# A change to a kernel

A Trainium2 kernel in raw Bass. Each change is traced through the code before it is run; then its result is given, and at the end why.

## The inputs

From the reference program:

~~~python
D_MODEL = 1024
BATCH = 1
SEQ = 256
DEPTH = 2
DN_HEADS = 8
DN_HEAD_DIM = 128
DN_WIDTH = DN_HEADS * DN_HEAD_DIM
DN_CONV = 4
DN_CHUNK = 64
SWA_Q_HEADS = 16
SWA_KV_HEADS = 2
SWA_HEAD_DIM = 64
SWA_GROUP = SWA_Q_HEADS // SWA_KV_HEADS
SWA_WIDTH = SWA_Q_HEADS * SWA_HEAD_DIM
SWA_KV_WIDTH = SWA_KV_HEADS * SWA_HEAD_DIM
WINDOW = 128
SWA_BLOCK = 128
ROPE_THETA = 500000.0
ROPE_DIM = SWA_HEAD_DIM // 4
D_FF = 2816
FFN_CONV = 3
EPS = 1e-6
IN_SIZES = (3 * DN_WIDTH, DN_WIDTH, DN_HEADS, DN_HEADS, SWA_WIDTH, SWA_KV_WIDTH, SWA_KV_WIDTH, D_MODEL, D_MODEL)
IN_TOTAL = 4 * DN_WIDTH + 2 * DN_HEADS + SWA_WIDTH + 2 * SWA_KV_WIDTH + 2 * D_MODEL
ATT_HEADS = 8
ATT_HEAD_DIM = 64
ATT_WIDTH = ATT_HEADS * ATT_HEAD_DIM
IDX_HEADS = 4
IDX_DIM = 64
TOPK_MAX = 256
Q_BLOCK = 128
M_HEADS = 4
M_HEAD_DIM = 128
M_WIDTH = M_HEADS * M_HEAD_DIM
CHUNK = 128
CONV_K = 4
ROPE_THETA_2 = 10000.0
_drawn_inputs = setup_inputs
def setup_inputs(seed=0):
    out = dict(first_inputs(seed))
    for name, value in second_inputs(seed + 1).items():
        if name != "x":
            out[name + "_2"] = value
    return out
def setup_inputs(seed=0):
    import zlib
    import numpy as np
    out = dict(_drawn_inputs(seed))
    spreads = {}
    factors = {'norm_mix': 2.865,
     'dn_norm': 3.683,
     'swa_q_norm': 8.0,
     'swa_k_norm': 8.0,
     'ffn_conv_b': 3.102,
     'ffn1_norm_2': 4.249,
     'mix_norm_2': 2.928,
     'conv_b_2': 25.696,
     'q_norm_2': 8.0,
     'k_norm_2': 8.0,
     'm_norm_2': 6.422,
     'ffn2_norm_2': 6.161}
    for name, (base, spread) in spreads.items():
        noise = np.random.default_rng([zlib.crc32(name.encode()), seed]).standard_normal(out[name].shape)
        drawn = base * np.exp(spread * noise) if base else spread * noise
        out[name] = jnp.asarray(drawn.astype(out[name].dtype))
    for name, factor in factors.items():
        out[name] = (out[name] * factor).astype(out[name].dtype)
    return out
~~~

## The kernel

This version passes the check below. Parts that the changes do not touch are left out, as marked.

~~~python
from contextlib import ExitStack
import numpy as np
import concourse.bass as bass
from concourse import mybir
F32 = mybir.dt.float32
I32 = mybir.dt.int32
F32R = mybir.dt.float32r
ALU = mybir.AluOpType
ACT = mybir.ActivationFunctionType
AXX = mybir.AxisListType.X
P = 128
T = 256
# ... lines 13 to 29 left out
BLOCK = 16
# ... lines 31 to 37 left out
COL_EPS, COL_QS, COL_INV, COL_HPI, COL_ONE, COL_KS, COL_LOW, COL_HIGH, COL_MLOW, COL_MHIGH = range(10)
# ... lines 39 to 81 left out
V_ROWS = (67, 96, 88, 70)
R_ALOG, R_DTB, R_SINK, R_GB, R_ALL = 0, 16, 32, 64, 80
# ... lines 84 to 87 left out
ROPE = (4, 0, 1, 2, 3)
# ... lines 89 to 136 left out
def build(nc, a, out):
# ... lines 138 to 144 left out
    SI, SPLIT = {}, []
# ... lines 146 to 157 left out
    R = {key: r for r, key in enumerate(k for k in turns if k[0] not in unbanked)}
    with ExitStack() as ctx:
        def sb(name, *shape, dt=F32):
            return ctx.enter_context(nc.sbuf_tensor(name, list(shape), dt))
        bank = [ctx.enter_context(nc.psum_tensor(f"bank{i}", [P, 512], F32)) for i in range(8)]
        L, B = bank[0:2], bank[2:8]
# ... lines 164 to 167 left out
        vcol = sb("vcol", P, 8, P)
        heads = sb("heads", P, R_ALL)
# ... lines 170 to 187 left out
        swq = sb("swq", P, KT, T)
# ... lines 189 to 204 left out
        Y, YT, W = ar(12288, 4, 4, P), ar(14336, 4, 4, P), ar(16384, 4, 4, P)
# ... lines 206 to 257 left out
        posf, ta, tb_, tc_ = (gab[:, i, :] for i in range(4))
# ... lines 259 to 266 left out
        def col(i):
            return K[:, C_COL + i:C_COL + i + 1]
        ident, ones = k(C_IDENT), k(C_ONES)
        def vc(tile, l, row):
            return vcol[:, VT[tile, l], row:row + 1]
# ... lines 272 to 276 left out
        def block_rows(g, q):
            rows_of = slice(32 * q, 32 * q + 32)
            to = gathered[rows_of, :].rearrange("p (c s m) -> p s c m", c=BLOCK, s=2)[:, :, :, 4 * g:4 * g + 4]
            return to, LL[rows_of, g, :, rows_of].rearrange("p j (s c) -> p s c j", s=2)
        def block_place(q):
            rows_of = slice(32 * q, 32 * q + 32)
            to = Y.rearrange("p g j t -> p (g j) t")[rows_of, :, rows_of].rearrange("p m (s r) -> p m s r", s=2)
            return to, spread_turned[rows_of, :].rearrange("p (r s m) -> p m s r", r=BLOCK, s=2)
        def sem(name):
            return ctx.enter_context(nc.semaphore(name))
# ... lines 287 to 295 left out
        mod_summed = sem("mod_summed")
# ... lines 297 to 320 left out
        vector_order = sem("vector_order")
# ... lines 322 to 326 left out
        c_exp = sem("c_exp")
        c_ready = sem("c_ready")
        side_landed = [ctx.enter_context(nc.semaphore(f"side_landed{i}")) for i in range(2)]
# ... lines 330 to 335 stand in the diff
        squares_added = sem("squares_added")
        r_turned = sem("r_turned")
        r_column = sem("r_column")
# ... lines 339 to 347 left out
        chunk_modulated = sem("chunk_modulated")
# ... lines 349 to 357 left out
        y_updated = sem("y_updated")
        y_zeroed = sem("y_zeroed")
        z_done = sem("z_done")
        blocks_gathered = sem("blocks_gathered")
        blocks_inverted = sem("blocks_inverted")
# ... lines 363 to 427 left out
        for n, l, c in xs:
            X0[n, l] = total_x
            x_steps.append([total_x + (u + 1) * c // 4 for u in range(4)])
            total_x += c
        def release(key):
            kind, l, i = key
            if kind == "turn":
                return rope_added, 5 * l + ROPE.index(i) + 1
# ... lines 436 to 445 left out
            if kind in ("swq", "z", "ga", "gb", "vm"):
# ... lines 447 to 520 left out
        def _(sp):
            def load_chunk(q):
                kind, l, i = chunks[q]
                if q >= NS:
# ... lines 525 to 531 left out
                    else:
                        sp.wait_ge(chunk_modulated, n_used)
# ... lines 534 to 594 left out
        def _(pe):
# ... lines 596 to 683 left out
                last.then_inc(norm_sum, 1)
            def special(kind, l, ni):
                n = WIDE if kind == "s1" else T
# ... lines 687 to 692 stand in the diff
                last.then_inc(keys_turned, 1)
            def turn_rinv(ni):
                pe.wait_ge(norm_factor, ni + 1)
# ... lines 696 to 707 left out
            def rope_squares_summed(l, j):
                n = 5 * l + ROPE.index(j)
                pe.wait_ge(rope_squared, n + 1)
                if j == ROPE[0]:
                    pe.wait_ge(in_copied, INC["s1", l, 0])
                else:
                    pe.wait_ge(rope_factor, n)
                mm(B[2][:, :], k(C_BLK), RSQ[j], start=True, stop=True).then_inc(rope_sum, 1)
                cnt["rs"] += 1
            def rope_turn(l, j):
                at = ROPE.index(j)
                pe.wait_ge(rope_normed, 5 * l + at + 1)
                if at >= early_turns:
                    pe.wait_ge(*release(PREV["turn", l, j]))
                    to = L[R["turn", l, j] % 2]
                else:
                    to = B[4]
                    if at:
                        pe.wait_ge(rope_added, 5 * l + at)
                    else:
                        pe.wait_ge(d_x, l + 1)
                src = swq[:, 2 * j:2 * j + 2, :] if j < 4 else kd[:, :, :]
                mm(to[:, :], k(C_PERM1), src, start=True, stop=True).then_inc(rope_turned, 1)
                cnt["rn"] += 1
                cnt["rp"] += 1
# ... lines 733 to 742 left out
            def scores(lot, g_of, first=0, past=4):
                for h4 in range(first, past):
# ... lines 745 to 749 left out
                    mm(b[:, 0:P], swq[lo:lo + 64, hh // 2, 0:P], kk[:, 0:P], start=True, stop=True)
                    mm(b[:, P:3 * P], swq[lo:lo + 64, hh // 2, P:T], kk, start=True, stop=True).then_inc(scores_done, 1)
# ... lines 752 to 861 left out
            def mod_reduce(l, g):
# ... lines 863 to 868 left out
                last.then_inc(mod_summed, 1)
# ... lines 870 to 876 left out
            def weigh_ring(c):
                q = Q["ada", 0, c]
                pe.wait_ge(w_landed[q % NS], landed[q])
                weigh_start(c, slot(q)[:, 0:2 * D].rearrange("p (t n) -> p t n", t=KT), chunk_weighed)
            def reduce_start(g, made):
                r = R["adr", 0, g]
                for c in made:
# ... lines 884 to 890 stand in the diff
            for u, b in enumerate((B[3], B[4], B[5], B[2])):
                for m in range(2):
# ... lines 893 to 906 stand in the diff
                tr(B[v // 4][:, (v % 4) * P:(v % 4) * P + n], rowst[0:n, v, :], ident[0:n, 0:n])
# ... lines 908 to 916 stand in the diff
                    linear3(("qkv", l, i), h_high, h_low)
                    if i == 0:
                        turn_keys(l)
                for i in range(4):
                    linear3(("swq", l, i), h_high, h_low)
                    if i == 2:
                        mod_reduce(l, 2)
                    for n in (8 * l + 2 * i, 8 * l + 2 * i + 1):
                        pe.wait_ge(head_squared, n + 1)
# ... lines 926 to 944 stand in the diff
                pe.wait_ge(d_gcc, l + 1)
                def prepared(g):
                    c, h0, b = g // 2, 4 * (g % 2), 3 * (g % 2)
# ... lines 948 to 973 left out
                def turned_back(k_, g):
                    n = 12 * l + 4 * k_ + g
                    pe.wait_ge(y_updated, 16 * l + 4 + (4 * (k_ - 1) + g + 1 if k_ else 0))
# ... lines 977 to 985 left out
                def offdiag_times(k_, g):
                    n = 12 * l + 4 * k_ + g
                    pe.wait_ge(y_updated, 16 * l + 4 + (4 * (k_ - 1) + g + 1 if k_ else 0))
# ... lines 989 to 996 left out
                def inverse_times(k_, g):
# ... lines 998 to 1000 left out
                    if k_ or g >= 2:
                        pe.wait_ge(y_updated, 16 * l + 4 + 4 * k_ + g - 1)
# ... lines 1003 to 1011 left out
                rope_turn(l, 2)
# ... lines 1013 to 1016 left out
                rope_turn(l, 3)
# ... lines 1018 to 1034 left out
                for hh in range(2):
                    pe.wait_ge(y_updated, last_level + hh + 1)
# ... lines 1037 to 1039 left out
                for hh in range(2):
                    pe.wait_ge(y_updated, last_level + 3 + hh)
# ... lines 1042 to 1085 left out
            for l in range(LAYERS):
# ... lines 1087 to 1116 left out
                def index(hh):
# ... lines 1118 to 1122 left out
                    mm(b[:, P:3 * P], swq[lo:lo + 64, 4 + hh // 2, P:T], kk, start=True, stop=True).then_inc(index_done, 1)
# ... lines 1124 to 1180 left out
        def _(dve):
            v = nc.vector
            count = [0]
            def then(*ins):
                for i in ins:
                    i.then_inc(v_chain, 1)
                count[0] += len(ins)
                dve.wait_ge(v_chain, count[0])
            made = [0]
            def split(upto):
                while made[0] < min(upto, len(SPLIT)):
                    n = made[0]
                    q = Q[SPLIT[n]]
                    dve.wait_ge(chunk_rounded, n + 1)
                    high, low = halves(n)
                    v.tensor_tensor(low, wide(q), high.bitcast(F32), ALU.subtract).then_inc(chunk_split, 1)
                    made[0] += 1
            def modulate(n):
# ... lines 1199 to 1208 left out
                for t in range(1, KT):
# ... lines 1210 to 1212 left out
                    else:
                        ins.then_inc(chunk_modulated, 1)
            def modulation(l, g):
                n, va = GROUPS.index((l, g)), VT[0, l]
                dve.wait_ge(mod_summed, n + 1)
                cols = modc[:, KT * g:KT * g + KT]
                v.tensor_tensor(cols, L[R["adr", l, g] % 2][:, 0:KT], vcol[:, va, KT * g:KT * g + KT], ALU.add).then_inc(mod_ready, 1)
# ... lines 1220 to 1223 left out
            def scale(ni, cols, shift):
                dve.wait_ge(x_done, x_steps[ni][3])
                dve.wait_ge(norm_factor, ni + 1)
                for t in range(KT + 1):
# ... lines 1228 to 1230 left out
                    if t >= 1:
                        dve.wait_ge(h_rounded, KT * ni + t)
                        v.scalar_tensor_tensor(out=h_low[:, t - 1, :], in0=tmp[:, t - 1, :], scalar=modc[:, shift + t - 1:shift + t],
                                               in1=h_high[:, t - 1, :].bitcast(F32), op0=ALU.add, op1=ALU.subtract).then_inc(norm_ready, 1)
# ... lines 1235 to 1245 left out
            def add_squares(ni):
                dve.wait_ge(squares_ready, 4 * ni + 4)
                then(v.tensor_tensor(SQ[:, 0:4, :], SQ[:, 0:4, :], SQ[:, 4:8, :], ALU.add))
                v.tensor_tensor(SQ[:, 0:2, :], SQ[:, 0:2, :], SQ[:, 2:4, :], ALU.add).then_inc(squares_added, 1)
# ... lines 1250 to 1254 left out
            def half_step(u, kc, l, fi):
                pair_ready(kc, l, fi, u)
                xx = x[:, 2 * u:2 * u + 2, :]
                v.scalar_tensor_tensor(out=xx, in0=B[u][:, :].rearrange("p (m t) -> p m t", m=2), scalar=0.5, in1=xx,
                                           op0=ALU.mult, op1=ALU.add).then_inc(x_done, 1)
# ... lines 1260 to 1283 left out
            def rope(pieces, cos, sin, factors, temp, between=None, halfway=None):
# ... lines 1285 to 1296 left out
                for j, (src, _, _) in enumerate(pieces):
# ... lines 1298 to 1305 left out
                    v.tensor_tensor(src, src, rt, ALU.add).then_inc(rope_added, 1)
# ... lines 1307 to 1316 left out
            def masked(store, lot, mask, sink, third=None):
# ... lines 1318 to 1322 left out
                for h4 in range(4):
# ... lines 1324 to 1327 left out
                    v.scalar_tensor_tensor(out=rows[:, h4, :], in0=B[n % 3][:, 0:384], scalar=0.125, in1=mask,
                                               op0=ALU.mult, op1=ALU.add).then_inc(rows_masked, 1)
# ... lines 1330 to 1338 left out
                if sink is not None:
                    then(last)
                    last = v.tensor_tensor(sm2(14 + buf, 4), nm, sk, ALU.add)
                last.then_inc(rows_max, 1)
            def normalised(store, lot, sink):
# ... lines 1344 to 1348 left out
                if sink is not None:
                    then(v.tensor_tensor(rs, rs, sm(14 + buf, 8), ALU.add))
# ... lines 1351 to 1354 left out
            def attention_gated(l, last_copies):
                mask, sink = K[:, C_SWA:C_SWA + 384], heads[:, R_SINK + 16 * l:R_SINK + 16 * l + 16]
# ... lines 1357 to 1417 left out
            v.tensor_tensor(ccol[:, :], ccol[:, :], modc[:, 0:KT], ALU.mult).then_inc(c_ready, 1)
            dve.wait_ge(c_ready, 1)
# ... lines 1420 to 1423 left out
            modulate(1)
            modulate(2)
            dve.wait_ge(inputs_landed, 16 * N_IN)
# ... lines 1427 to 1443 stand in the diff
                then(v.scalar_tensor_tensor(out=ta, in0=tb_, scalar=-6.28125, in1=ta, op0=ALU.mult, op1=ALU.add))
                then(v.scalar_tensor_tensor(out=ta, in0=tb_, scalar=-(2 * np.pi - 6.28125), in1=ta, op0=ALU.mult, op1=ALU.add))
                then(v.tensor_scalar(ta, ta, 3.1415925, -3.1415925, ALU.min, ALU.max))
                v.scalar_tensor_tensor(out=tc_, in0=ta, scalar=-1.0, in1=ta, op0=ALU.mult, op1=ALU.max).then_inc(start_v, 1)
                dve.wait_ge(start_a, 1)
# ... lines 1449 to 1458 stand in the diff
                    angles()
                dve.wait_ge(chunk_multiplied, M["s1", l, 0] + 1)
                dve.wait_ge(keys_staged, l + 1)
                dtb = heads[:, R_DTB + 8 * l:R_DTB + 8 * l + 8]
                then(*[v.tensor_tensor(sm2(1, 8)[:, tt], B[4 + tt][:, 256:264], dtb, ALU.add) for tt in range(2)])
                v.scalar_tensor_tensor(out=sm(2), in0=sm(1), scalar=-1.0, in1=sm(1), op0=ALU.mult, op1=ALU.min).then_inc(d_x, 1)
                vb = VT[1, l]
                for i in range(12):
                    split(SI["qkv", l, i] + 3)
                    conv(("qkv", l, i), 12 * l + i, lambda tap, m: vcol[:, vb, 24 * tap + 2 * i + m:24 * tap + 2 * i + m + 1])
                dve.wait_ge(d_e, l + 1)
                then(v.scalar_tensor_tensor(out=sm(3), in0=sm(1), scalar=0.0, in1=sm(3), op0=ALU.max, op1=ALU.add),
# ... lines 1471 to 1473 left out
                rope_piece = lambda j: swq[:, 2 * j:2 * j + 2, :] if j < 4 else kd[:, :, :]
                halves_of = lambda ap: ap.rearrange("p (m t) -> p m t", m=2)
                def rope_norm(j):
                    dve.wait_ge(rope_factor, 5 * l + ROPE.index(j) + 1)
# ... lines 1478 to 1480 left out
                def rope_turned_in(j):
                    at = ROPE.index(j)
                    dve.wait_ge(rope_turned, 5 * l + at + 1)
                    turned_bank = L[R["turn", l, j] % 2] if at >= early_turns else B[4]
                    then(v.tensor_tensor(halves_of(rtmp), halves_of(turned_bank[:, :]), over(sinr[:, :], 2), ALU.mult),
                         v.tensor_tensor(rope_piece(j), rope_piece(j), over(cosr[:, :], 2), ALU.mult))
# ... lines 1487 to 1497 stand in the diff
                rope_norm(0)
                rope_turned_in(4)
                split(SI["swq", l, 3] + 3)
# ... lines 1501 to 1509 left out
                def exponents(g):
# ... lines 1511 to 1517 left out
                    if c == 0:
                        ins.append(v.tensor_tensor(kc[:, h0:h0 + 4], gb_[:, :, P - 1], gcc[:, 0, h0:h0 + 4], ALU.subtract))
                    then(*ins)
                    then(v.tensor_tensor(tu, tl, over(k(C_MU), 4), ALU.add))
# ... lines 1522 to 1535 left out
                def invert_blocks():
# ... lines 1537 to 1539 left out
                    then(v.tensor_scalar(inverse, ct[:, :, 1, :], col(COL_MHIGH), None, ALU.mult))
                    then(v.scalar_tensor_tensor(out=inverse, in0=ct[:, :, 0, :], scalar=col(COL_MLOW), in1=inverse, op0=ALU.mult, op1=ALU.add))
                    v.memset(ar(10752, BLOCK * BLOCK)[:, 0:BLOCK * BLOCK:BLOCK + 1], 1.0).then_inc(v_chain, 1)
                    count[0] += 1
                    for j in range(1, BLOCK - 1):
# ... lines 1545 to 1548 left out
                        then(v.tensor_tensor(inverse[:, 0:j, j + 1:BLOCK], inverse[:, 0:j, j + 1:BLOCK], part, ALU.add))
                    wide_rows = spread.rearrange("p (r h c) -> p r h c", r=BLOCK, h=2)
                    by_row = inverse.rearrange("p c r -> p r c")
                    then(v.tensor_scalar(wide_rows[:, :, 0, :], by_row, col(COL_LOW), None, ALU.mult),
                         v.tensor_scalar(wide_rows[:, :, 1, :], by_row, col(COL_HIGH), None, ALU.mult))
# ... lines 1554 to 1560 stand in the diff
                    if k_ < 2:
                        v.tensor_tensor(W[:, g, :, :], f4(B[g % 2][:, :]), over(k(C_LV + k_ * P), 4), ALU.mult).then_inc(w_copied, 1)
                    else:
                        v.tensor_copy(W[0:64, g, :, 0:64], f4(B[g % 2][0:64, 0:256])).then_inc(w_copied, 1)
                def subtracted(k_, g):
                    dve.wait_ge(yinv_done, 12 * l + 4 * k_ + g + 1)
                    b_ = B[2 + 2 * (g % 2)]
                    if k_ < 2:
                        v.tensor_tensor(Y[:, g, :, :], Y[:, g, :, :], f4(b_[:, :]), ALU.subtract).then_inc(y_updated, 1)
                    else:
                        v.tensor_tensor(Y[0:64, g, :, 64:P], Y[0:64, g, :, 64:P], f4(b_[0:64, 0:256]), ALU.subtract).then_inc(y_updated, 1)
# ... lines 1572 to 1616 left out
                for i in range(4):
# ... lines 1618 to 1623 left out
                    v.tensor_tensor(mrg[:, 2 * i:2 * i + 2, :], mrg[:, 2 * i:2 * i + 2, :], y2, ALU.add).then_inc(merged, 1)
# ... lines 1625 to 1627 left out
                for i in range(4):
# ... lines 1629 to 1631 left out
                    for m in range(2):
                        t = 2 * i + m
                        v.scalar_tensor_tensor(out=x[:, t, :], in0=LV[R[key] % 2][:, m, :], scalar=modc[:, 16 + t:17 + t],
                                                   in1=x[:, t, :], op0=ALU.mult, op1=ALU.add).then_inc(x_done, 1)
# ... lines 1636 to 1639 left out
                for i in range(FP):
# ... lines 1641 to 1646 left out
                    causal_taps(LV[R["ua", l, i] % 2], fb.rearrange("p (m t) -> p m t", m=2), 3,
                                lambda tap, m: vcol[:, vf, FT * tap + 2 * i + m:FT * tap + 2 * i + m + 1],
                                lambda m: vcol[:, vf, 66 + 2 * i + m:67 + 2 * i + m], fconv_done)
# ... lines 1650 to 1658 left out
                def gated_step(u, l=l):
                    pair_ready("ud", l, l, u)
                    for t in (2 * u, 2 * u + 1):
                        v.scalar_tensor_tensor(out=x[:, t, :], in0=B[t // 2][:, (t % 2) * T:(t % 2) * T + T], scalar=modc[:, 40 + t:41 + t],
                                                   in1=x[:, t, :], op0=ALU.mult, op1=ALU.add).then_inc(x_done, 1)
# ... lines 1664 to 1666 left out
                else:
                    into_norm(4, gated_step, lambda t: vcol[:, VT[3, 0], t:t + 1])
            for l in range(LAYERS):
                ni, vd = 4 + 3 * l, VT[3, l]
                gated_ffn("g1", "u1", "d1", l, 2 + 2 * l)
                into_norm(ni + 1, lambda u: half_step(u, "d1", l, 2 + 2 * l), lambda t: vcol[:, vd, 8 + t:9 + t])
# ... lines 1673 to 1678 left out
                gb0 = heads[:, R_GB + 8 * l:R_GB + 8 * l + 8]
                ins = [v.memset(vaug[:, :, :, 128:129], 1.0)]
                for tt in range(2):
                    r, b = rcol[:, tt:tt + 1], B[4 + tt]
                    ins += [v.scalar_tensor_tensor(out=sm2(1, 4)[:, tt], in0=b[:, 248:252], scalar=r, in1=gb0[:, 0:4], op0=ALU.mult, op1=ALU.add),
# ... lines 1684 to 1687 left out
                for n, (kind, i, t0) in enumerate((("aq", 0, 0), ("aq", 1, 2), ("qi", 0, 4))):
                    dve.wait_ge(chunk_multiplied, M[kind, l, i] + 1)
                    v.tensor_tensor(swq[:, t0:t0 + 2, :], LV[R[kind, l, i] % 2], over(rinv[:, :], 2), ALU.mult).then_inc(q_scaled, 1)
                    split(SI[kind, l, i] + 3)
                    if n == 1:
                        dve.wait_ge(m_l, l + 1)
                        then(v.tensor_scalar(sm(6, 8), sm(2, 8), -1.0, 0.0, ALU.mult, ALU.max))
                        v.tensor_tensor(sm(0, 8), sm(6, 8), sm(4, 8), ALU.add).then_inc(m_gates, 1)
# ... lines 1696 to 1698 left out
                v.tensor_tensor(sm(18, 8), sm(1, 8), sm(19, 8), ALU.add).then_inc(m_columns, 1)
# ... lines 1700 to 1716 left out
                def index(hh):
                    dve.wait_ge(index_read, 4 * l + hh + 1)
                    ins = []
                    for c, cols in ((0, slice(0, P)), (1, slice(P, 3 * P))):
                        src, w = IT[:, hh % 2, cols], wi[:, c, hh:hh + 1]
                        if hh:
                            ins.append(v.scalar_tensor_tensor(out=IX[:, cols], in0=src, scalar=w, in1=IX[:, cols], op0=ALU.mult, op1=ALU.add))
                        else:
                            ins.append(v.tensor_scalar(IX[:, cols], src, w, None, ALU.mult))
# ... lines 1726 to 1734 left out
                for i in range(4):
# ... lines 1736 to 1738 left out
                    conv(("qk", l, i), 24 + 4 * l + i, lambda tap, m: vcol[:, vd, 24 + 8 * tap + 2 * i + m:25 + 8 * tap + 2 * i + m])
# ... lines 1740 to 1742 left out
                    if i == 1:
                        then(v.tensor_tensor(IW, IX, K[:, C_CAUS:C_CAUS + 384], ALU.add))
# ... lines 1745 to 1748 left out
                then(v.tensor_tensor(IM, IM, K[:, C_CAUS:C_CAUS + 384], ALU.add))
# ... lines 1750 to 1753 left out
                then(*[v.scalar_tensor_tensor(out=mS[:, c, :, :], in0=f4(B[3 + c][:, :]), scalar=float(P) ** -0.5, in1=mT[:, c, :, :],
# ... lines 1755 to 1757 left out
                v.scalar_tensor_tensor(out=mKX, in0=f4(B[5][:, :]), scalar=float(P) ** -0.5, in1=bcast(ca, P), op0=ALU.mult, op1=ALU.mult).then_inc(m_kx, 1)
# ... lines 1759 to 1776 left out
                v.tensor_reduce(sm(27, 8), f8(mX), AXX, ALU.add).then_inc(m_w, 1)
# ... lines 1778 to 1797 left out
                def out_step(i):
# ... lines 1799 to 1802 left out
                    v.tensor_tensor(xx, xx, LV[R[key] % 2], ALU.add).then_inc(x_done, 1)
                into_norm(ni + 2, out_step, lambda t: vcol[:, vd, 16 + t:17 + t])
                gated_ffn("g2", "u2", "d2", l, 3 + 2 * l)
                if l + 1 < LAYERS:
                    into_norm(7, lambda u: half_step(u, "d2", l, 3 + 2 * l), lambda t: vcol[:, VT[3, 1], t:t + 1])
# ... lines 1808 to 1811 left out
        def _(act):
            a_ = nc.scalar.activation
            count = [0]
            def then(*ins):
                for i in ins:
                    i.then_inc(a_chain, 1)
                count[0] += len(ins)
                act.wait_ge(a_chain, count[0])
            def rsqrt(dst, src, scale, bias, name):
                then(a_(dst, src, ACT.Ln, bias=col(COL_EPS), scale=scale))
                a_(dst, dst, ACT.Exp, bias=bias, scale=-0.5).then_inc(name, 1)
            made = [0]
            def split(upto):
                while made[0] < min(upto, len(SPLIT)):
                    n = made[0]
                    q = Q[SPLIT[n]]
                    act.wait_ge(w_landed[q % NS], landed[q])
                    if n >= 2:
                        act.wait_ge(chunk_multiplied, M[SPLIT[n - 2]] + 1)
                    a_(halves(n)[0], wide(q), ACT.Copy).then_inc(chunk_rounded, 1)
                    made[0] += 1
# ... lines 1833 to 1835 left out
            def norm(ni, shift, ahead, behind=0, made_squares=0):
                nc.scalar.preload_act_table_set("natural_log_exp_and_others")
                for u in range(made_squares, 4):
                    norm_squares(ni, u)
# ... lines 1840 to 1845 stand in the diff
                    a_(h_high[:, t, :], tmp[:, t, :], ACT.Identity, bias=modc[:, shift + t:shift + t + 1], scale=1.0).then_inc(h_rounded, 1)
            def norm_later(ni, cols, ahead, updates=None):
                nc.scalar.preload_act_table_set("natural_log_exp_and_others")
# ... lines 1849 to 1899 left out
            def copy_turned(store):
# ... lines 1901 to 1904 left out
                a_(store[1][n % 2], B[3 + n % 2][:, 0:384], ACT.Copy).then_inc(probs_copied, 1)
                turned[0] += 1
            def round_pair(store):
# ... lines 1908 to 1910 left out
                a_(high[pair % len(high)], banks[pair % len(banks)][:, 0:T], ACT.Copy).then_inc(pair_rounded, 1)
                pairs[0] += 1
            def gate_out(l, c):
# ... lines 1914 to 1917 left out
                a_(buf[:, 2 * i:2 * i + 2, :], LV[R[key] % 2], ACT.Copy).then_inc(in_copied, 1)
            def attention_gated(l):
# ... lines 1920 to 1928 left out
                for lot in range(4):
# ... lines 1930 to 1941 left out
                    else:
                        factor(3)
                        for i in range(4):
                            act.wait_ge(out_normed, 4 * l + i + 1)
                            a_(oH[:, 2 * i:2 * i + 2, :], oT[:, 2 * i:2 * i + 2, :], ACT.Copy).then_inc(out_rounded, 1)
# ... lines 1947 to 1950 left out
            def round_hidden(kb, kc, l, fi, i):
# ... lines 1952 to 1955 left out
                a_(hidH[:, i % 3, :], HT[:, i % 2, :], ACT.Copy).then_inc(hid_rounded, 1)
# ... lines 1957 to 1964 left out
            for dst, src in small_loads[8:ACT_LOADS]:
                act.dma_start(dst, src).then_inc(inputs_landed, 16)
            for l in range(LAYERS):
# ... lines 1968 to 1974 stand in the diff
                act.wait_ge(chunk_multiplied, M["s1", l, 0] + 1)
                ins = [a_(ktok[0][:, tt, :, :].rearrange("p g (c n) -> p g c n", c=2),
                          B[4 + tt][:, 0:P].rearrange("p (g n) -> p g n", g=2).unsqueeze(2).to_broadcast([P, 2, 2, 64]), ACT.Copy) for tt in range(2)]
                ins += [a_(vtok[:, tt, :], B[4 + tt][:, P:2 * P], ACT.Copy) for tt in range(2)]
# ... lines 1979 to 1983 left out
                a_(sm(3), sm(3), ACT.Ln, bias=col(COL_ONE), scale=1.0).then_inc(d_e, 1)
                split(SI["qkv", l, 0] + 2)
                act.wait_ge(keys_turned, l + 1)
                a_(kd[:, :, :], B[2][:, :].rearrange("p (g t) -> p g t", g=2), ACT.Copy).then_inc(in_copied, 1)
                vb = VT[1, l]
                for i in range(13):
                    if i < 12:
                        split(SI["qkv", l, i] + 3)
                        first_tap(("qkv", l, i), 12 * l + i, lambda m: vcol[:, vb, 72 + 2 * i + m:73 + 2 * i + m])
                    if l == 0 and i == 0:
                        act.wait_ge(start_v, 3)
                        then(a_(sinr[:, :], ta, ACT.Sin))
                        a_(cosr[:, :], tc_, ACT.Sin, bias=col(COL_HPI), scale=-1.0).then_inc(start_a, 1)
# ... lines 1997 to 1999 left out
                def rope_factor_made(j):
                    act.wait_ge(rope_sum, 5 * l + ROPE.index(j) + 1)
                    rsqrt(RSQ[j], B[2][:, :], 1.0 / 64, 0.0, rope_factor)
                    sums[0] += 1
                def z_out(i):
                    act.wait_ge(chunk_multiplied, M["z", l, i] + 1)
                    a_(zbuf[:, 2 * i:2 * i + 2, :], LV[R["z", l, i] % 2], ACT.Copy).then_inc(in_copied, 1)
                for i in range(4):
                    split(SI["swq", l, i] + 3)
                    act.wait_ge(chunk_multiplied, M["swq", l, i] + 1)
                    a_(swq[:, 2 * i:2 * i + 2, :], LV[R["swq", l, i] % 2], ACT.Copy).then_inc(in_copied, 1)
                    for n in (8 * l + 2 * i, 8 * l + 2 * i + 1):
                        act.wait_ge(head_sum_done, n + 1)
# ... lines 2013 to 2026 stand in the diff
                    tu, tl = TU[:, g % 2, :], TL[:, g % 2, :]
                    then(a_(tu, tu, ACT.Exp))
# ... lines 2029 to 2034 left out
                def gather(g):
                    act.wait_ge(d_rows, 4 * l + g + 1)
                    for q in range(4 if g < 3 else 2):
                        ins = a_(*block_rows(g, q), ACT.Copy)
                    ins.then_inc(blocks_gathered, 1)
                beta, nbe, kc = sm2(4, 8), sm2(7, 8), sm(8, 8)
                def scaled_kv(g):
# ... lines 2042 to 2044 left out
                    for j in range(4):
                        kcf = kc[:, h0 + j:h0 + j + 1] if c == 0 else nbe[:, 1, h0 + j:h0 + j + 1]
                        a_(KX[:, g, j, :], for_k[:, j * P:(j + 1) * P], ACT.Copy, scale=kcf)
                    for j in range(4):
                        ins = a_(VX[:, g, j, :], for_v[:, j * P:(j + 1) * P], ACT.Copy, scale=beta[:, c, h0 + j:h0 + j + 1])
                    ins.then_inc(kv_ready, 1)
# ... lines 2051 to 2059 stand in the diff
                gather(3)
                z_out(2)
                act.wait_ge(d_coef, l + 1)
                for g in range(3):
# ... lines 2064 to 2074 stand in the diff
                    if k_ < 2:
                        a_(YT[:, g, :, :], src[:, :].rearrange("p (a b) -> p a b", a=4), ACT.Copy).then_inc(yt_copied, 1)
                    else:
                        a_(YT[0:64, g, :, 0:64], src[0:64, 0:256].rearrange("p (a b) -> p a b", a=4), ACT.Copy).then_inc(yt_copied, 1)
# ... lines 2079 to 2090 left out
                for i in range(4):
                    split(SI["swo", l, i] + 2)
                    act.wait_ge(merged, 8 * l + 4 + i + 1)
                    a_(h_high[:, 2 * i:2 * i + 2, :], mrg[:, 2 * i:2 * i + 2, :], ACT.Copy).then_inc(merge_rounded, 1)
# ... lines 2095 to 2107 left out
            for l in range(LAYERS):
                ni, vd = 4 + 3 * l, VT[3, l]
                norm_later(ni, lambda t: vcol[:, vd, t:t + 1], SI["g1", l, 0] + 2)
# ... lines 2111 to 2114 left out
                norm_later(ni + 1, lambda t: vcol[:, vd, 8 + t:9 + t], SI["s2", l, 0] + 2)
# ... lines 2116 to 2118 left out
                ins = [a_(ktok[1][:, tt, g, :].rearrange("p (c n) -> p c n", c=2),
                          B[4 + tt][:, 128 * g:128 * g + 64].unsqueeze(1).to_broadcast([P, 2, 64]), ACT.Copy, scale=rcol[:, tt:tt + 1])
                       for tt in range(2) for g in range(2)]
                ins += [a_(vtok[:, tt, 0:64], B[4 + tt][:, 64:128], ACT.Copy, scale=rcol[:, tt:tt + 1]) for tt in range(2)]
# ... lines 2123 to 2126 left out
                a_(kd[:, :, :], B[2][:, :].rearrange("p (g t) -> p g t", g=2), ACT.Copy).then_inc(in_copied, 1)
                act.wait_ge(m_pre, l + 1)
                then(a_(sm(4, 8), sm(3, 8), ACT.Exp))
                a_(sm(4, 8), sm(4, 8), ACT.Ln, bias=col(COL_ONE), scale=1.0).then_inc(m_l, 1)
# ... lines 2131 to 2133 left out
                then(a_(mAR[:, 0, :, :], B[3][:, :].rearrange("p (a b) -> p a b", a=4), ACT.Copy))
                a_(mAR[:, 1, :, :], B[4][:, :].rearrange("p (a b) -> p a b", a=4), ACT.Copy).then_inc(m_arc, 1)
                def values_out(i):
# ... lines 2137 to 2140 left out
                    then(a_(vaug[:, 0, 2 * i:2 * i + 2, 0:P], src[:, 0], ACT.Copy, scale=rcol[:, 0:1]))
                    a_(vaug[:, 1, 2 * i:2 * i + 2, 0:P], src[:, 1], ACT.Copy, scale=rcol[:, 1:2]).then_inc(in_copied, 1)
# ... lines 2143 to 2151 left out
                for i in range(5):
                    if i == 0:
                        split(SI["qk", l, 1] + 1)
                        for t in range(KT):
                            ins = a_(hW[:, t, :], x[:, t, :], ACT.Identity, bias=0.0, scale=vcol[:, vd, 8 + t:9 + t])
                        ins.then_inc(h_whole, 1)
                    if i < 4:
                        first_tap(("qk", l, i), 24 + 4 * l + i, lambda m: vcol[:, vd, 48 + 2 * i + m:49 + 2 * i + m],
                                  lambda m: vcol[:, vd, 56 + 2 * i + m:57 + 2 * i + m])
# ... lines 2161 to 2171 left out
                then(a_(mCA[:, 0:2, 0:129], two(B[3])[:, :, 0:129], ACT.Copy))
                a_(mCA[:, 2:4, 0:129], two(B[4])[:, :, 0:129], ACT.Copy).then_inc(m_ca, 1)
# ... lines 2174 to 2192 left out
                a_(atH[:, 4:8, :], mO, ACT.Copy).then_inc(m_rounded, 1)
# ... lines 2194 to 2201 left out
            for u, b in enumerate((B[4], B[5], L[0], L[1])):
                act.wait_ge(final_transposed, u + 1)
                a_(xin2[:, :, 256 * u:256 * u + 256], b[:, :].rearrange("p (c n) -> p c n", c=2), ACT.Copy).then_inc(final_copied, 1)
        @block.gpsimd
        def _(pool):
# ... lines 2207 to 2212 left out
            def then(*ins):
                for i in ins:
                    i.then_inc(pool_order, 1)
                pooled[0] += len(ins)
                pool.wait_ge(pool_order, pooled[0])
            def side_sum(j):
                n = GROUPS.index((SIDE[j][0], SIDE[j][1] // 4))
                pool.wait_ge(side_landed[j % 2], 16 * (j // 2 + 1))
                if n >= 2:
                    pool.wait_ge(mod_summed, n - 1)
# ... lines 2223 to 2227 left out
                g_.tensor_tensor(acc[:, n % 2, c0:c0 + 256], w[:, 0, :], w[:, 1, :], ALU.add).then_inc(side_summed, 1)
            pool.wait_ge(c_ready, 1)
            pool.wait_ge(k_landed, 16)
            for l in range(LAYERS):
# ... lines 2232 to 2249 left out
                g_.memset(Y[:, :, :, :], 0.0).then_inc(y_zeroed, 1)
                pool.wait_ge(y_updated, 16 * l + 4)
# ... lines 2252 to 2280 left out
~~~

## The check

Each version is built for the chip and then run in the instruction-level simulator with its race detector on. The run must end, and the outputs must be finite and agree with the reference within bounds. A version can fail by a data race, a semaphore race, a deadlock, NaN or inf, wrong values, a read of memory that it has not written, or a refusal by the build. The simulator fills memory that was never written with NaN and refuses most reads of bytes that still belong to an earlier tile.

## Change 1, to the kernel above

~~~diff
--- before.py
+++ after.py
@@ -330,6 +330,7 @@
         side_summed = sem("side_summed")
         mod_ready = sem("mod_ready")
         start_v = sem("start_v")
+        vectors_copied = sem("vectors_copied")
         pair_down = sem("pair_down")
         keys_staged = sem("keys_staged")
         keys_turned = sem("keys_turned")
@@ -687,6 +688,8 @@
                 token_major3((kind, l, 0), lambda tt: B[4 + tt][:, 0:n], norm=ni)
             def turn_keys(n):
                 pe.wait_ge(keys_staged, n + 1)
+                if n == 0:
+                    pe.wait_ge(start_v, 2)
                 for g in range(2):
                     for tt in range(2):
                         last = tr(B[2][:, g * T + tt * P:g * T + (tt + 1) * P], ktok[n // 2][:, tt, g, :], ident)
@@ -884,7 +887,7 @@
                     for m in range(2):
                         at = 2 * (c % 4) + m
                         last = mm(L[r % 2][:, at:at + 1], acc[:, g, at * P:(at + 1) * P], ones[:, 0:1], start=True, stop=True)
-                last.then_inc(mod_summed, 1)
+                return last
             pe.wait_ge(c_landed, 48)
             tr(L[1][:, 0:KT], crow[0:KT, :], ident[0:KT, 0:KT]).then_inc(c_turned, 1)
             pe.wait_ge(x_landed, 16)
@@ -893,14 +896,15 @@
                     for tt in range(2):
                         last = tr(b[:, m * T + tt * P:m * T + (tt + 1) * P], xin[:, tt, (2 * u + m) * P:(2 * u + m + 1) * P], ident)
                 last.then_inc(start_transposed, 1)
-            pe.wait_ge(c_ready, 1)
-            weigh_ring(5)
             pe.wait_ge(x_done, 4)
             for u in range(4):
                 sum_pair(0, u)
-            for j in range(2):
+            pe.wait_ge(c_ready, 1)
+            weigh_ring(5)
+            def weigh_side(j):
                 pe.wait_ge(side_landed[j], 16)
                 weigh_start(SIDE[j][1], side[j][:, :].rearrange("p (t n) -> p t n", t=KT), side_summed)
+            weigh_side(0)
             pe.wait_ge(inputs_landed, 16 * N_IN)
             for v in range(8):
                 n = V_ROWS[v % 3] if v < 6 else V_ROWS[3]
@@ -908,9 +912,12 @@
             mm(B[2][:, P:P + R_ALL], ones[0:1, :], hrow[0:1, 0:R_ALL], start=True, stop=True)
             pe.wait_ge(start_v, 1)
             mm(B[2][:, T:2 * T], ones[0:1, :], posf[0:1, :], start=True, stop=True).then_inc(start_transposed, 1)
+            weigh_side(1)
+            pe.wait_ge(chunk_modulated, 4)
+            reduce_start(1, (4, 6, 7)).then_inc(mod_summed, 1)
+            reduce_start(0, (0,))
             pe.wait_ge(chunk_modulated, 5)
-            reduce_start(0, (0, 1))
-            reduce_start(1, (4, 6, 7))
+            reduce_start(0, (1,)).then_inc(mod_summed, 1)
             for l in range(LAYERS):
                 special("s1", l, 2 * l)
                 for i in range(12):
@@ -926,19 +933,22 @@
                         if n >= 2:
                             pe.wait_ge(head_factor, n - 1)
                         mm(B[n % 2][:, :], ones, HSQ[:, n % 8, :], start=True, stop=True).then_inc(head_sum_done, 1)
-                    if i == 0:
+                    if i == 1:
                         if l == 0:
                             pe.wait_ge(k_landed, 16)
                         pe.wait_ge(d_glog, l + 1)
                         mm(B[5][:, 0:16], k(C_TRIU), sm(0), start=True, stop=True).then_inc(decay_sums, 1)
-                    else:
-                        rope_squares_summed(l, ROPE[i - 1])
-                        if i >= 2:
-                            rope_turn(l, ROPE[i - 2])
+                        rope_squares_summed(l, 4)
+                    if i == 2:
+                        rope_squares_summed(l, 0)
+                        rope_turn(l, 4)
+                        rope_squares_summed(l, 1)
+                    if i == 3:
+                        rope_squares_summed(l, 2)
+                        rope_turn(l, 0)
                 linear3(("z", l, 0), h_high, h_low)
-                rope_squares_summed(l, 2)
+                rope_squares_summed(l, 3)
                 rope_turn(l, 1)
-                rope_squares_summed(l, 3)
                 glog = sm2(0, 8)
                 pe.wait_ge(head_normed, 8 * l + 8)
                 pe.wait_ge(silu_done, 12 * l + 12)
@@ -1427,17 +1437,11 @@
             v.tensor_copy(posf[0:1, :], posi[:, :]).then_inc(start_v, 1)
             modulate(3)
             modulate(4)
-            split(1)
-            dve.wait_ge(start_transposed, 5)
-            ins = []
-            for n in range(8):
-                r = V_ROWS[n % 3] if n < 6 else V_ROWS[3]
-                ins.append(v.tensor_copy(vcol[:, n, 0:r], B[n // 4][:, (n % 4) * P:(n % 4) * P + r]))
-            ins.append(v.tensor_copy(heads[:, :], B[2][:, P:P + R_ALL]))
-            ins.append(v.tensor_scalar(ta, B[2][:, T:2 * T], col(COL_INV), None, ALU.mult))
-            then(*ins)
-            v.tensor_scalar(tb_, ta, float(1 / (2 * np.pi)), 12582912.0, ALU.mult, ALU.add).then_inc(start_v, 1)
+            dve.wait_ge(vectors_copied, 1)
             def angles():
+                dve.wait_ge(start_transposed, 5)
+                then(v.tensor_scalar(ta, B[2][:, T:2 * T], col(COL_INV), None, ALU.mult))
+                v.tensor_scalar(tb_, ta, float(1 / (2 * np.pi)), 12582912.0, ALU.mult, ALU.add).then_inc(start_v, 1)
                 dve.wait_ge(k_landed, 16)
                 dve.wait_ge(start_v, 2)
                 then(v.tensor_scalar(tb_, tb_, 12582912.0, None, ALU.subtract))
@@ -1449,10 +1453,11 @@
                 then(v.tensor_scalar(nea[:, :], nea[:, :], -1.0, None, ALU.mult))
             for l in range(LAYERS):
                 va = VT[0, l]
-                split(SI["s1", l, 0] + 1)
                 if l == 0:
+                    dve.wait_ge(mod_summed, 2)
                     modulation(0, 0)
                     modulation(0, 1)
+                split(SI["s1", l, 0] + 1)
                 scale(2 * l, lambda t: scol[:, t:t + 1], 0)
                 split(SI["s1", l, 0] + 2)
                 if l == 0:
@@ -1487,11 +1492,11 @@
                     v.tensor_tensor(rope_piece(j), rope_piece(j), halves_of(rtmp), ALU.add).then_inc(rope_added, 1)
                     dve.wait_ge(rope_added, 5 * l + at + 1)
                 split(SI["swq", l, 0] + 3)
+                split(SI["swq", l, 1] + 3)
                 dve.wait_ge(decay_sums, l + 1)
                 v.tensor_copy(sm(5), B[5][:, 0:16]).then_inc(d_gcc, 1)
                 dve.wait_ge(d_egc, l + 1)
                 v.scalar_tensor_tensor(out=sm(7), in0=sm(4), scalar=-1.0, in1=sm(6), op0=ALU.mult, op1=ALU.mult).then_inc(d_coef, 1)
-                split(SI["swq", l, 1] + 3)
                 rope_norm(4)
                 split(SI["swq", l, 2] + 3)
                 modulation(l, 2)
@@ -1554,7 +1559,7 @@
                     v.transpose(spread_turned, spread).then_inc(blocks_inverted, 1)
                     dve.wait_ge(blocks_inverted, l + 1)
                     dve.wait_ge(y_zeroed, l + 1)
-                    for q in range(2):
+                    for q in range(4):
                         v.tensor_copy(*block_place(q)).then_inc(y_updated, 1)
                 def product_masked(k_, g):
                     dve.wait_ge(winv_done, 12 * l + 4 * k_ + g + 1)
@@ -1840,6 +1845,12 @@
                 split(ahead)
                 act.wait_ge(norm_sum, ni + 1)
                 rsqrt(rinv[:, :], B[4][:, 0:T], 1.0 / D, 0.0, norm_factor)
+                if ni == 0:
+                    act.wait_ge(start_transposed, 5)
+                    for n in range(8):
+                        r = V_ROWS[n % 3] if n < 6 else V_ROWS[3]
+                        a_(vcol[:, n, 0:r], B[n // 4][:, (n % 4) * P:(n % 4) * P + r], ACT.Copy)
+                    a_(heads[:, :], B[2][:, P:P + R_ALL], ACT.Copy).then_inc(vectors_copied, 1)
                 split(behind)
                 for t in range(KT):
                     act.wait_ge(h_scaled, KT * ni + t + 1)
@@ -1968,7 +1979,7 @@
                 if l == 0:
                     norm(0, 0, 0, SI["s1", 0, 0] + 1)
                     split(SI["s1", 0, 0] + 2)
-                    act.wait_ge(start_v, 2)
+                    act.wait_ge(vectors_copied, 1)
                     a_(nea[:, :], heads[:, R_ALOG:R_ALOG + 16], ACT.Exp).then_inc(start_a, 1)
                 else:
                     norm(2 * l, 0, SI["s1", l, 0] + 2)
@@ -2013,14 +2024,13 @@
                         if n >= 2:
                             act.wait_ge(head_normed, n - 1)
                         rsqrt(RV[:, n % 2, :], B[n % 2][:, :], 1.0, col(COL_QS) if n % 8 < 4 else 0.0, head_factor)
-                    if i == 0:
+                    if i == 1:
                         act.wait_ge(d_gcc, l + 1)
                         a_(sm(6), sm(5), ACT.Exp).then_inc(d_egc, 1)
-                    else:
-                        rope_factor_made(ROPE[i - 1])
+                    for j in ((), (4,), (0, 1), (2,))[i]:
+                        rope_factor_made(j)
                 split(SI["z", l, 0] + 3)
                 z_out(0)
-                rope_factor_made(2)
                 rope_factor_made(3)
                 def exponents(g):
                     act.wait_ge(d_exponent, 4 * l + g + 1)
@@ -2051,9 +2061,9 @@
                 exponents(0)
                 exponents(1)
                 gather(0)
+                split(SI["z", l, 3] + 1)
                 z_out(1)
                 gather(1)
-                split(SI["z", l, 3] + 1)
                 exponents(2)
                 exponents(3)
                 gather(2)
@@ -2064,11 +2074,6 @@
                     scaled_kv(g)
                 z_out(3)
                 scaled_kv(3)
-                act.wait_ge(blocks_inverted, l + 1)
-                act.wait_ge(y_zeroed, l + 1)
-                for q in (2, 3):
-                    to, of = block_place(q)
-                    a_(to, of, ACT.Copy).then_inc(y_updated, 1)
                 def copy_back(k_, g):
                     act.wait_ge(yt_turned, 12 * l + 4 * k_ + g + 1)
                     src = B[3 + 2 * (g % 2)]
~~~

### Trace

1. Hunks in the diff's order.
- New semaphore `vectors_copied`.
- `turn_keys(0)` also waits `start_v` 2 (bank B[2]).
- `reduce_start` returns `last` instead of incrementing `mod_summed`.
- PE start: `sum_pair(0, u)` goes before `weigh_ring(5)`; `weigh_side(1)` goes after the vector transposes; the reductions run group 1, then group 0 chunk 0, then group 0 chunk 1 (acc, L, `mod_summed`).
- PE: the decay matmul moves to i == 1, and the rope sums and turns are rescheduled (B[5], B[2], B[4]).
- DVE: the vector copies go away, `angles()` makes `ta` and `tb_`, and the DVE waits `vectors_copied`.
- DVE: `mod_summed` 2 is waited before `modulation(0, 0)`; two splits move.
- DVE writes all four `block_place` quarters (Y).
- ACT copies vcol and heads in `norm(0)`; the `nea` wait changes.
- ACT: decay and rope factors are rescheduled, the z split moves, and its two block copies go away.

2. Is `reduce_start` still sound as a function? `return last` stands at the depth of `for c in made`, so all chunks of a tuple are issued first. The middle call, `reduce_start(0, (0,))`, has no increment, but `reduce_start(0, (1,)).then_inc(mod_summed, 1)` follows on PE, where matmuls complete in program order. The total stays 2.

3. Who reads the count? `mod_summed` 1 used to mean that group 0 was reduced; it now means group 1. The DVE's `modulation(0, 0)` would wait only n + 1 = 1, but the added `dve.wait_ge(mod_summed, 2)` covers both groups and both L banks. Its own waits are then redundant.

4. The other printed reader is the Pool: `if n >= 2: pool.wait_ge(mod_summed, n - 1)`, before `g_.tensor_tensor(acc[:, n % 2, c0:c0 + 256], ...)`. The old start order and the DVE's n + 1 rule make GROUPS begin (0,0), (0,1), so n = 2 is the next group and writes acc slot 0. It waits for value 1. Before, value 1 came from the last matmul reading `acc[:, 0, ...]`. Now it comes from the last matmul of `reduce_start(1, (4, 6, 7))`, which reads slot 1. The readers of slot 0 come later: `reduce_start(0, (0,))` reads columns 0 to 255 (at = 0, 1), and `reduce_start(0, (1,))` reads 256 to 511 after `chunk_modulated` 5.

5. Does another wait order those? `side_landed[0]` for j = 2 needs 32. Its reload needs the first side tile consumed, which `weigh_side(0)` does well before the reductions. `side_landed[1]` likewise follows `weigh_side(1)`, also ahead of them. `c_ready` and `k_landed` are earlier still. Pool lines 2223 to 2227 and 2232 to 2249, and the SP's side loads, are left out, so an incidental later edge cannot be excluded. Among printed edges none puts the slot-0 reads before the Pool's write. The same hole covers the DVE's write of chunk 1: `chunk_modulated` 5 is not implied by `mod_summed` 1, which follows only 4.

6. Are the vector copies on ACT ordered? PE's fifth `start_transposed` increment is on the posf matmul, after all eight transposes and the heads matmul. ACT waits for 5, then reads B[0], B[1], B[2] and writes 32-bit SBUF; PSUM reads are legal there. The DVE read of B[2][:, T:2T] comes in `angles()`, behind `vectors_copied` 1, so ACT and DVE do not meet in B[2].

7. Next writer of B[2]: `turn_keys(0)`. `keys_staged` is raised by ACT after its copies, and `start_v` 2 is raised after the DVE read of B[2], which `then` waits for. This closes.

8. Start-up cycle? ACT waits `start_transposed` 5; PE needs `start_v` 1, which the DVE posts before `modulate(3)`; the DVE waits `vectors_copied` only afterwards. PE's `x_done` 4 and squares do not need `weigh_ring`. The DVE's `mod_summed` 2 needs only `chunk_modulated` 5, posted by the DVE's own earlier modulates, and PE's side tiles. No cycle appears. `start_v` still counts posf, `tb_`, `tc_` as 1, 2, 3, all by the DVE.

9. Rope schedule, l = 0. At i = 1 PE posts `decay_sums` 1 and `rope_sum` 1. The DVE has split through swq 1 + 3, which ACT rounds at the start of its i = 1, then posts `d_gcc`; ACT posts `d_egc` and factor 1. At i = 2 PE sums j = 0 after factor 1, turns j = 4 after `rope_normed` 1, and sums j = 1 after factor 2; ACT makes (0, 1). At i = 3 the sum of j = 2 waits factor 3, and turn 0 waits `rope_normed` 2 and `rope_added` 1; the DVE runs `rope_norm(0)` and then `rope_turned_in(4)`, which needs only turn 4. At z 0 the sum of j = 3 waits factor 4. ACT's lists `((), (4,), (0, 1), (2,))` plus 3 match the order (4, 0, 1, 2, 3). The producer of `rope_squared` is left out.

10. Y: four DVE increments of `y_updated` replace two and two, so the total 16l + 4 holds. `y_zeroed` and `blocks_inverted` are still waited by the DVE, which now does all four copies. The moved z split waits at most for z chunk 1, which `z_out(1)` waited for anyway.

11. Weighing: steps 6 to 10 close on printed lines. The open fault is in step 4: swapping which group posts `mod_summed` 1 was repaired for the DVE but not for the Pool, whose write to acc slot 0 has lost its guard against PE's reads. A hidden SP or Pool wait could cover it, which keeps a pass possible. The expected first failure is a data race on `acc`.

Verdict before the run: it fails with a data race (chance of passing: 39 in 100).

### Result

The version passed the check. It also gave the right result on a Trainium2 chip.

## Why change 1 passed

A near version failed with a data race:

~~~text
PsumBankConflict: PSUM bank conflict (core 0): PE WRITE(bank4) and the earlier DVE READ(bank4) both use PSUM bank 4, partitions 0-31, and nothing orders them: the earlier instruction is DVE instruction #71 and engine PE is only synchronized with DVE instructions through #70.
[cut]
~~~

From that version to this one:

~~~diff
--- before.py
+++ after.py
@@ -689,4 +689,6 @@
             def turn_keys(n):
                 pe.wait_ge(keys_staged, n + 1)
+                if n == 0:
+                    pe.wait_ge(start_v, 2)
                 for g in range(2):
                     for tt in range(2):
~~~

The most exposed place is bank 4, which is `B[2]`. The change moved the DVE read `v.tensor_scalar(ta, B[2][:, T:2 * T], ...)` into `angles()`, called after `scale(...)`. The s1 products therefore no longer imply it. `keys_staged` comes from ACT, whose copies of `B[4 + tt]` follow `chunk_multiplied`; its new wait, `vectors_copied`, is its own increment. None of these follows the DVE read, while `turn_keys(0)` overwrites all of `B[2]`.

Before the change the read stood ahead of `scale`, and ACT waited `start_v` 2 before the `nea` exponent, so `keys_staged` covered it.

Now `pe.wait_ge(start_v, 2)` does. `then(...)` makes the DVE wait for the `ta` instruction before `tb_` posts `start_v` 2. It does not deadlock: reaching `angles()` needs no result of `turn_keys`.

The near version differs only in lacking that wait. Its message names a PE write and an earlier DVE read of bank 4 (#71), with PE synchronized only through #70: the write is likely the transpose in `turn_keys(0)`, the read likely the `ta` one. The deciding rule, from the Trainium skill's PSUM page and the message, is that two engines on one bank and quadrant must be ordered. This version also gave the right result on a chip.

The trace in hindsight. The forecast was wrong. Step 7 closed the real danger correctly, but step 11 ranked step 4's Pool write to `acc` slot 0 above it. That suspicion went from "no printed edge" to "has lost its guard". Step 5 had already named the SP's side loads as a possible source of the edge, and the printed lines could not show the write unordered. The passing run reports no race there; which wait orders the pair is not printed, and a simulator pass alone does not settle it for the chip.

Step 4 also inferred the order of `GROUPS`, which is not printed, and step 11 treated the old value 1 as the Pool's guard although step 5 had left other edges open. What the printed code did show is the matched edit: `dve.wait_ge(mod_summed, 2)` for the DVE, and `pe.wait_ge(start_v, 2)` for the moved bank read. Step 7 did not say why `keys_staged` alone had become too weak, which is the point the near version's run confirms. Step 10 said that the moved z split waits at most for z chunk 1, but ACT's `split` also waits `w_landed` for the chunk that it rounds.

To carry over. When a PSUM read moves later on its engine, check that the next writer of that bank waits on something posted after the read. A semaphore from a third engine that used to imply it may no longer do so.
